# A change to a kernel

A Trainium2 kernel in Tile for eight cores. Each change is traced through the code before it is run; then its result is given, and at the end why.

## The inputs

From the reference program:

~~~python
D_MODEL = 1024
BATCH = 1
SEQ = 2048
DEPTH = 1
CHUNK = 64
D_MIX = D_MODEL
HEAD_DIM = 64
N_HEADS_A = 8
N_HEADS_B = 8
D_A = N_HEADS_A * HEAD_DIM
D_B = N_HEADS_B * HEAD_DIM
SG_BLOCK = 128
Q_BLOCK = 128
D_FF = 2816
CONV_W = 3
EPS = 1e-6
D_IN = 2 * D_A + 3 * D_B + N_HEADS_B
kernel_name = "hymba_gmlp_fox_convffn"
_drawn_inputs = setup_float32
def setup_float32(seed: int = 0) -> dict:
    key = jax.random.key(0)
    ks = jax.random.split(key, 14)
    L = DEPTH
    nrm = jax.random.normal
    return {
        "x": nrm(ks[0], (BATCH, SEQ, D_MODEL), jnp.float32),
        "norm_mix_g": 1.0 + 0.02 * nrm(ks[1], (L, D_MODEL), jnp.float32),
        "w_in": nrm(ks[2], (L, D_MODEL, D_IN), jnp.float32) * D_MODEL ** -0.5,
        "f_bias": 3.0 + 0.5 * nrm(ks[3], (L, N_HEADS_B), jnp.float32),
        "sg_ln_g": 1.0 + 0.02 * nrm(ks[4], (L, N_HEADS_A, HEAD_DIM), jnp.float32),
        "sg_w": nrm(ks[5], (L, N_HEADS_A, SG_BLOCK, SG_BLOCK), jnp.float32) * SG_BLOCK ** -0.5,
        "sg_b": 1.0 + 0.1 * nrm(ks[6], (L, N_HEADS_A, SG_BLOCK), jnp.float32),
        "w_out": nrm(ks[7], (L, D_MIX, D_MODEL), jnp.float32) * D_MIX ** -0.5,
        "norm_ffn_g": 1.0 + 0.02 * nrm(ks[8], (L, D_MODEL), jnp.float32),
        "w_up": nrm(ks[9], (L, D_MODEL, 2 * D_FF), jnp.float32) * D_MODEL ** -0.5,
        "w_conv": nrm(ks[10], (L, CONV_W, 2 * D_FF), jnp.float32) * CONV_W ** -0.5,
        "b_conv": 0.02 * nrm(ks[11], (L, 2 * D_FF), jnp.float32),
        "w_down": nrm(ks[12], (L, D_FF, D_MODEL), jnp.float32) * D_FF ** -0.5,
        "norm_final_g": 1.0 + 0.02 * nrm(ks[13], (D_MODEL,), jnp.float32),
    }
def setup_float32(seed=0):
    import zlib
    import numpy as np
    out = dict(_drawn_inputs(seed))
    spreads = {}
    factors = {'norm_mix_g': 3.347,
     'sg_ln_g': 7.966,
     'norm_ffn_g': 12.255,
     'b_conv': 24.799,
     'norm_final_g': 20.645,
     'sg_b': 2.865}
    for name, (base, spread) in spreads.items():
        noise = np.random.default_rng([zlib.crc32(name.encode()), seed]).standard_normal(out[name].shape)
        drawn = base * np.exp(spread * noise) if base else spread * noise
        out[name] = __import__('jax').numpy.asarray(drawn.astype(out[name].dtype))
    for name, factor in factors.items():
        out[name] = (out[name] * factor).astype(out[name].dtype)
    return out
def setup_inputs():
    return {k: jnp.asarray(v).astype(jnp.bfloat16) for k, v in setup_float32(0).items()}
~~~

## The kernel

This version passes the check below. Lines that stand in the diff are not repeated here, as marked.

~~~python
import numpy as np
import concourse.bass as bass
from concourse import mybir
BF = mybir.dt.bfloat16
F32 = mybir.dt.float32
AF = mybir.ActivationFunctionType
ALU = mybir.AluOpType
AX = mybir.AxisListType
NEG = -1.0e30
EPS = 1e-6
GROUPS = [list(range(8))]
NJ = 22
# ... lines 13 to 30 stand in the diff
    SYNC = mybir.DependencyInfo(mybir.DependencyClass.Sync, mybir.DependencyReason.DATA)
    def gate(dma, on):
        tc.add_manual_dep(dma.ins, on.ins.name, SYNC, reason="pace the weight loads")
    cpool_cm = tc.sbuf_pool(name="const", bufs=1)
    cpool = cpool_cm.__enter__()
    big_cm = tc.sbuf_pool(name="big", bufs=1)
# ... lines 37 to 44 stand in the diff
    w_up += [big.tile([128, 8, 2, 256], BF, name=f"w_up{c}", offset=LATE + 8192 * (c - 8)) for c in range(8, 11)]
    x2 = big.tile([128, 2, 1024], F32, name="x2", offset=X2)
    prm_a = cpool.tile([128, 24], F32, name="prm_a")
    prm_b = cpool.tile([128, 88], F32, name="prm_b")
    prm_c = cpool.tile([128, 88], F32, name="prm_c")
    gfin = cpool.tile([128, 1024], BF, name="gfin")
    eps = cpool.tile([128, 1], F32, name="eps")
    mhalf = cpool.tile([128, 2], F32, name="mhalf")
    h2T = cpool.tile([128, 8, 258], BF, name="h2T")
# ... lines 54 to 104 stand in the diff
        q_snd = big.tile([64, 8, 256], BF, name="q_snd", offset=LATE + 10272)
# ... lines 106 to 146 stand in the diff
                         start=(k == 0), stop=(k == 7))
        V.tensor_tensor(out=fa[:], in0=fps[:, 0:16].rearrange("p (m h) -> p m h", m=2),
                        in1=fb[:].unsqueeze(1).to_broadcast([128, 2, 8]), op=ALU.add)
        S.activation(out=fe[:], in_=fa[:], func=AF.Abs)
        S.activation(out=fe[:], in_=fe[:], func=AF.Exp, scale=-1.0)
        S.activation(out=fe[:], in_=fe[:], func=AF.Ln, bias=1.0)
# ... lines 153 to 165 stand in the diff
        r2 = sp.tile([24, 256], F32, name="r2")
        V.tensor_copy(out=ch[:], in_=cps[0:24, 0:256])
# ... lines 168 to 187 stand in the diff
                        src = ps[64 * e:64 * e + 64, (c - 1) * 256:(c + 1) * 256].rearrange("p (c t) -> p c t", c=2)
                        dst = sv[:, e, c - 1:c + 1, :]
                        if e == 0:
                            S.activation(out=dst, in_=src, func=AF.Copy, scale=0.125 if w == 0 else 1.0)
                        else:
                            V.tensor_scalar(out=dst, in0=src, scalar1=0.125 if w == 0 else 1.0, scalar2=None, op0=ALU.mult)
        with tc.collective(replica_groups=GROUPS, shared_outs=[qT[:], kT[:], vr[:]], sems=2) as cc:
            s_qk, s_v = cc.sems
            n = cc.remote_dma_broadcast_einops(
                kT[67:70, :].rearrange("p (r t) -> p r t", r=8), c_snd[:], remote_sem=s_qk, rearrange="R (S a) t -> S a R t")
            nv = cc.remote_dma_broadcast_einops(
                vr[:].rearrange("p (r m) d -> p r (m d)", r=8), v_snd[:].rearrange("p s m d -> p s (m d)"),
                remote_sem=s_v, rearrange="R p S f -> S p R f")
            n += cc.remote_dma_broadcast_einops(
                qT[0:64, :].rearrange("p (r t) -> p r t", r=8), q_snd[:], remote_sem=s_qk, rearrange="R p S f -> S p R f")
            n += cc.remote_dma_broadcast_einops(
# ... lines 204 to 388 stand in the diff
                    in0=tp[:, 512 * hh:512 * hh + 512].rearrange("p (k t) -> p k t", k=4),
# ... lines 390 to 403 stand in the diff
                              in_=halo_r[:].rearrange("p r f -> p (r f)")[:, bass.ds(pid * 16, 16)].rearrange("p (k t) -> p k t", k=8))
            acc = pp.tile([128, 1024], F32, name="acc", tag="acc", bufs=2)
            acts = []
            def down(j, at):
                for nn in range(2):
                    T.matmul(acc[:, nn * 512:(nn + 1) * 512], lhsT=at[:], rhs=w_dn[j // 2][:, j % 2, nn * 512:(nn + 1) * 512],
                             start=(j == 0), stop=(j == NJ - 1))
            for j in range(NJ):
                ps = pp.tile([128, 512], F32, name="up", tag="up", bufs=4)
                for a in range(2):
                    for k in range(8):
                        T.matmul(ps[:, a * 256:a * 256 + 130], lhsT=w_up[j // 2][:, k, a, (j % 2) * 128:(j % 2) * 128 + 128],
                                 rhs=h2T[:, k, m * 128:m * 128 + 130], start=(k == 0), stop=(k == 7))
                ts = []
                for a in range(2):
                    c = a * NJ + j
                    y = fp.tile([128, 128], F32, name=f"y{a}", tag=f"y{a}", bufs=3)
                    b0 = a * 256
                    S.activation(out=y[:], in_=ps[:, b0 + 2:b0 + 130], func=AF.Identity,
                                 bias=prm_c[:, 44 + c:45 + c], scale=prm_c[:, c:c + 1])
                    V.scalar_tensor_tensor(out=y[:], in0=ps[:, b0 + 1:b0 + 129], scalar=prm_b[:, 44 + c:45 + c], in1=y[:],
                                           op0=ALU.mult, op1=ALU.add)
                    z = fp.tile([128, 128], BF if a else F32, name=f"z{a}", tag=f"z{a}", bufs=3)
                    V.scalar_tensor_tensor(out=z[:], in0=ps[:, b0:b0 + 128], scalar=prm_b[:, c:c + 1], in1=y[:],
                                           op0=ALU.mult, op1=ALU.add)
                    ts.append(z)
                sg = fp.tile([128, 128], BF, name="sg", tag="sg", bufs=3)
                S.activation(out=sg[:], in_=ts[0][:], func=AF.Silu)
                at = fp.tile([128, 128], BF, name="at", tag="at", bufs=4)
                P.tensor_tensor(out=at[:], in0=sg[:], in1=ts[1][:], op=ALU.mult)
                acts.append(at)
                if j >= 2:
                    down(j - 2, acts[j - 2])
            down(NJ - 2, acts[NJ - 2])
            down(NJ - 1, acts[NJ - 1])
            x3 = fp.tile([128, 1024], F32, name="x3", tag="x3", bufs=2)
            jk = fp.tile([128, 1024], BF, name="jk", tag="jk", bufs=1)
            sf = fp.tile([128, 1], F32, name="sf", tag="sf", bufs=2)
            V.tensor_tensor(out=x3[:], in0=acc[:], in1=x2[:, m, :], op=ALU.add)
            S.activation(out=jk[:], in_=x3[:], func=AF.Square, accum_out=sf[:])
            V.tensor_scalar(out=sf[:], in0=sf[:], scalar1=1.0 / 1024, scalar2=EPS, op0=ALU.mult, op1=ALU.add)
            P.tensor_tensor(out=sf[:], in0=sf[:], in1=mhalf[:, 0:1], op=ALU.pow)
            y = fp.tile([128, 1024], BF, name="yo", tag="yo", bufs=2)
            V.scalar_tensor_tensor(out=y[:], in0=x3[:], scalar=sf[:], in1=gfin[:], op0=ALU.mult, op1=ALU.mult)
            with tc.collective(replica_groups=GROUPS, shared_outs=[o_all[m][:]], sems=1) as cc:
                (s_f,) = cc.sems
                n = cc.remote_dma_broadcast_einops(o_all[m][:], y[:], remote_sem=s_f, repeat="R p f -> S p R f")
                cc.wait_inc(s_f, n, acquire=[o_all[m][:]])
            nc.sync.dma_start(out=out[0].rearrange("(r m p) c -> m p r c", m=2, p=128)[m], in_=o_all[m][:])
    big_cm.__exit__(None, None, None)
    cpool_cm.__exit__(None, None, None)
~~~

## The check

Each version is built for the chip and then run in the instruction-level simulator with its race detector on. The run must end, and the outputs must be finite and agree with the reference within bounds. A version can fail by a data race, a semaphore race, a deadlock, NaN or inf, wrong values, a read of memory that it has not written, or a refusal by the build. The simulator fills memory that was never written with NaN and refuses most reads of bytes that still belong to an earlier tile. Tile gives a tile its slot at its first write; tiles of one tag take their slots in the order in which the code first writes them, while other ready work may be reordered; a deadlock over slots is found when the kernel is built. The race detector takes semaphore waits and drains, with what follows from them, as order. Queue order serves between TensorE's matmuls and transposes, except in the row-tile case below; on another engine it does not order a compute instruction's write after an earlier compute instruction's read, whatever the distance. It also counts as data races, when nothing orders them, two engines on one PSUM bank and 32-partition quadrant, reads included; two matmuls from different row tiles of one tiling mode into one bank and quadrant; and two Pool instructions in which different Q7 cores both read or both write the same 16 partitions, the cores being counted from each operand's start partition. A wait on an engine's compute instruction covers its earlier compute instructions. Most reads of SBUF or PSUM bytes last written under another tensor's name are refused, padding included.

## Change 1, to the kernel above

~~~diff
--- before.py
+++ after.py
@@ -13,18 +13,20 @@
 DFF = 2816
 def input_shard_spec():
     return {"x": (None, ("core_a", "core_b", "hbm"), None)}
-def _consts():
-    i = np.arange(128)
-    ident = np.eye(128, dtype=np.float32)
-    mask_ts = np.where(i[None, :] > i[:, None], NEG, 0.0).astype(np.float32)
-    mask_st = np.where(i[:, None] > i[None, :], NEG, 0.0).astype(np.float32)
-    negtri = np.where(i[:, None] <= i[None, :], -1.0, 0.0).astype(np.float32)
-    negone = -np.ones((128, 128), np.float32)
-    sel = np.zeros((128, 4), np.float32)
-    for a in range(3):
-        sel[:, a] = (i % 3 == a)
-    return np.concatenate([ident, mask_ts, mask_st, negtri, negone, sel], axis=1)
 def kernel(tc, ins, outs):
+    ET = mybir.EngineType
+    with tc.manual_schedule(engines={ET.PE, ET.Activation, ET.DVE, ET.SP}):
+        _kernel(tc, ins, outs)
+def _merge(a, b, lead=1):
+    n, res, done = max(len(a) - lead, 1), [], 0
+    for x, f in enumerate(a):
+        res.append(f)
+        if x + 1 >= lead:
+            upto = len(b) * (x + 2 - lead) // (n + 1)
+            res += b[done:upto]
+            done = max(done, upto)
+    return res + b[done:]
+def _kernel(tc, ins, outs):
     nc = tc.nc
     out = outs[0]
     V, S, P, T = nc.vector, nc.scalar, nc.gpsimd, nc.tensor
@@ -37,8 +39,9 @@
     big = big_cm.__enter__()
     WO, LATE, X2 = 45056, 45056 + 16384, 45056 + 16384 + 24576
     xs = cpool.tile([128, 2, 1024], BF, name="xs")
-    cf = cpool.tile([128, 644], F32, name="cf")
-    cb = cpool.tile([128, 384], BF, name="cb")
+    ident = cpool.tile([128, 128], BF, name="ident")
+    mask_ts = cpool.tile([128, 128], BF, name="mask_ts")
+    mask_st = cpool.tile([128, 128], BF, name="mask_st")
     w_out = big.tile([128, 8, 1024], BF, name="w_out", offset=WO)
     o_all = [big.tile([128, 8, 1024], BF, name=f"o_all{m}", offset=WO) for m in range(2)]
     w_up = [cpool.tile([128, 8, 2, 256], BF, name=f"w_up{c}") for c in range(8)]
@@ -54,51 +57,52 @@
     halo_s = cpool.tile([128, 16], BF, name="halo_s")
     halo_r = cpool.tile([128, 9, 16], BF, name="halo_r")
     w_vf = big.tile([128, 8, 520], BF, name="w_vf", offset=0)
-    w_qk = big.tile([128, 8, 1024], BF, name="w_qk", offset=8320)
-    w_ua = big.tile([128, 8, 1024], BF, name="w_ua", offset=8320 + 16384)
-    PT = [
-        big.tile([128, 16, 512], BF, name="PT0", offset=0),
-        big.tile([128, 12, 512], BF, name="PT1", offset=16384),
-    ]
+    w_qk = [big.tile([128, 8, 512], BF, name=f"w_qk{w}", offset=8320 + 8192 * w) for w in range(2)]
+    w_ua = [big.tile([128, 8, 512], BF, name=f"w_ua{w}", offset=8320 + 16384 + 8192 * w) for w in range(2)]
+    PT = [big.tile([128, 4096], BF, name=f"PT{e}", offset=8192 * e) for e in range(2)]
     w_dn = [big.tile([128, 2, 1024], BF, name=f"w_dn{c}", offset=4096 * c) for c in range(11)]
-    nc.sync.dma_start(out=xs[:, 0, :], in_=ins["x"][0, 0:128, :])
-    nc.scalar.dma_start(out=xs[:, 1, :], in_=ins["x"][0, 128:256, :])
-    ctab = nc.inline_tensor(_consts(), name="ctab")
-    nc.scalar.dma_start(out=cf[:], in_=ctab[:, :])
+    for m in range(2):
+        nc.sync.dma_start(out=xs[:, m, :], in_=ins["x"][0, m * 128:(m + 1) * 128, :])
     w_in = ins["w_in"][0].rearrange("(k p) c -> p k c", p=128)
     nc.sync.dma_start(out=w_vf[:], in_=w_in[:, :, 2048:2568])
+    for w in range(2):
+        nc.sync.dma_start(out=w_qk[w][:], in_=w_in[:, :, 1024 + 512 * w:1536 + 512 * w])
+    for w in (1, 0):
+        nc.sync.dma_start(out=w_ua[w][:], in_=w_in[:, :, 512 * w:512 * w + 512])
     with tc.sbuf_pool(name="st1", bufs=1) as sp, tc.psum_pool(name="psA", bufs=1) as pp:
-        def big_ps(name):
-            return pp.tile([128, 1024], F32, name=name, tag="S", bufs=3)
-        def sml_ps(name, dt=F32):
-            n = 512 if dt == F32 else 1024
-            return pp.tile([128, n], dt, name=name, tag="T", bufs=2)
+        def ps_a(name, dt=F32):
+            return pp.tile([128, 1024 if dt == F32 else 2048], dt, name=name, tag="A", bufs=2)
+        def ps_b(name):
+            return pp.tile([128, 512], F32, name=name, tag="B", bufs=2)
+        def ps_t(name, dt=F32):
+            return pp.tile([128, 512 if dt == F32 else 1024], dt, name=name, tag="T", bufs=2)
         prm_in_a = sp.tile([24, 128], BF, name="prm_in_a")
         prm_in_b = sp.tile([88, 128], BF, name="prm_in_b")
         prm_in_c = sp.tile([88, 128], BF, name="prm_in_c")
         fb = sp.tile([128, 8], BF, name="fb")
+        sel = sp.tile([24, 3], F32, name="sel")
+        ones = sp.tile([128, 128], F32, name="ones")
+        negtri = sp.tile([128, 128], F32, name="negtri")
+        negone = sp.tile([128, 128], F32, name="negone")
         lng = big.tile([128, 512], BF, name="lng", offset=LATE + 20544)
         sgw = big.tile([128, 8, 128], BF, name="sgw", offset=LATE + 21568)
         r8 = lambda ap: ap.rearrange("(k p) -> k p", p=128)
-        nc.scalar.dma_start(out=prm_in_a[0:8, :], in_=r8(ins["norm_mix_g"][0]))
-        nc.scalar.dma_start(out=prm_in_a[8:16, :], in_=r8(ins["norm_ffn_g"][0]))
-        nc.scalar.dma_start(out=prm_in_a[16:24, :], in_=ins["sg_b"][0])
-        nc.scalar.dma_start(out=fb[:], in_=ins["f_bias"][0].partition_broadcast(128))
-        for h in range(2):
-            nc.sync.dma_start(out=w_qk[:, 4 * h:4 * h + 4, :], in_=w_in[:, 4 * h:4 * h + 4, 1024:2048])
-        nc.scalar.dma_start(out=sgw[:], in_=ins["sg_w"][0].rearrange("h t s -> t h s"))
-        nc.scalar.dma_start(out=lng[:], in_=ins["sg_ln_g"][0].rearrange("h d -> (h d)").partition_broadcast(128))
-        for h in range(2):
-            nc.sync.dma_start(out=w_ua[:, 4 * h:4 * h + 4, :], in_=w_in[:, 4 * h:4 * h + 4, 0:1024])
-        nc.scalar.dma_start(out=prm_in_b[0:44, :], in_=r8(ins["w_conv"][0, 0]))
-        nc.scalar.dma_start(out=prm_in_b[44:88, :], in_=r8(ins["w_conv"][0, 1]))
-        nc.scalar.dma_start(out=prm_in_c[0:44, :], in_=r8(ins["w_conv"][0, 2]))
-        nc.scalar.dma_start(out=prm_in_c[44:88, :], in_=r8(ins["b_conv"][0]))
-        nc.scalar.dma_start(out=gfin[:], in_=ins["norm_final_g"][:].partition_broadcast(128))
         S.preload_act_table_set("natural_log_exp_and_others")
+        V.memset(ones[:], 1.0)
+        V.memset(negone[:], -1.0)
         V.memset(eps[:], EPS)
         V.memset(mhalf[:], -0.5)
-        V.memset(halo_r[:, 0, :], 0.0)
+        P.affine_select(out=ident[:], in_=ones[:], pattern=[[-1, 128]], compare_op=ALU.is_equal, fill=0.0, base=0,
+                        channel_multiplier=1)
+        P.dma_start(out=prm_in_a[0:8, :], in_=r8(ins["norm_mix_g"][0]))
+        P.dma_start(out=prm_in_a[8:16, :], in_=r8(ins["norm_ffn_g"][0]))
+        P.dma_start(out=prm_in_a[16:24, :], in_=ins["sg_b"][0])
+        P.dma_start(out=fb[:], in_=ins["f_bias"][0].partition_broadcast(128))
+        P.affine_select(out=negtri[:], in_=negone[:], pattern=[[1, 128]], compare_op=ALU.is_ge, fill=0.0, base=0,
+                        channel_multiplier=-1)
+        sel_np = (np.arange(24)[:, None] % 3 == np.arange(3)[None, :]).astype(np.float32)
+        P.dma_start(out=sel[:], in_=nc.inline_tensor(sel_np, name="sel_tab")[:, :])
+        P.dma_start(out=sgw[:], in_=ins["sg_w"][0].rearrange("h t s -> t h s"))
         qT = big.tile([128, 2048], BF, name="qT", offset=LATE)
         kT = big.tile([128, 2048], BF, name="kT", offset=LATE + 4096)
         vr = big.tile([128, 16, 65], BF, name="vr", offset=LATE + 8192)
@@ -106,41 +110,46 @@
         k_snd = big.tile([64, 8, 256], BF, name="k_snd", offset=LATE + 14368)
         c_snd = sp.tile([24, 256], BF, name="c_snd")
         v_snd = big.tile([128, 8, 2, 65], BF, name="v_snd", offset=LATE + 18464)
-        V.memset(qT[64:70, :], 1.0)
-        V.memset(qT[64:67, :], 0.0)
-        V.memset(kT[64:70, :], 1.0)
-        P.memset(v_snd[:], 1.0)
-        ident = cb[:, 0:128]
-        V.tensor_copy(out=cb[:], in_=cf[:, 0:384])
+        P.memset(qT[64:70, :], 1.0)
+        P.memset(qT[64:67, :], 0.0)
+        P.memset(kT[64:70, :], 1.0)
+        P.memset(v_snd[:, :, :, 64:65], 1.0)
+        zeros = sp.tile([128, 128], BF, name="zeros")
+        V.memset(zeros[:], 0.0)
+        V.memset(halo_r[:, 0, :], 0.0)
+        P.affine_select(out=mask_ts[:], in_=zeros[:], pattern=[[-1, 128]], compare_op=ALU.is_ge, fill=NEG, base=0,
+                        channel_multiplier=1)
+        P.affine_select(out=mask_st[:], in_=zeros[:], pattern=[[1, 128]], compare_op=ALU.is_ge, fill=NEG, base=0,
+                        channel_multiplier=-1)
         junk = sp.tile([128, 1024], BF, name="junk")
         ss = sp.tile([128, 2], F32, name="ss")
         rs = sp.tile([128, 2], F32, name="rs")
         xn = sp.tile([128, 2, 1024], BF, name="xn")
         hT = sp.tile([128, 8, 256], BF, name="hT")
+        tpa = ps_t("tpa", BF)
+        T.transpose(tpa[:, 0:24], prm_in_a[:], ident[0:24, 0:24])
         for m in range(2):
             S.activation(out=junk[:], in_=xs[:, m, :], func=AF.Square, accum_out=ss[:, m:m + 1])
             S.activation(out=rs[:, m:m + 1], in_=ss[:, m:m + 1], func=AF.Ln, bias=eps[:], scale=1.0 / 1024)
             S.activation(out=rs[:, m:m + 1], in_=rs[:, m:m + 1], func=AF.Exp, scale=-0.5)
+        for m in range(2):
             V.tensor_scalar(out=xn[:, m, :], in0=xs[:, m, :], scalar1=rs[:, m:m + 1], scalar2=None, op0=ALU.mult)
-        tpa = sml_ps("tpa", BF)
-        T.transpose(tpa[:, 0:24], prm_in_a[:], ident[0:24, 0:24])
-        V.tensor_copy(out=prm_a[:], in_=tpa[:, 0:24])
-        g_mix = prm_a[:, 0:8]
-        for m in range(2):
-            tp = sml_ps("tpx", BF)
+            if m == 0:
+                V.tensor_copy(out=prm_a[:], in_=tpa[:, 0:24])
+            tp = ps_b("tpx")[:].bitcast(BF)
             for k in range(8):
-                T.transpose(tp[:, k * 128:(k + 1) * 128], xn[:, m, k * 128:(k + 1) * 128], ident)
+                T.transpose(tp[:, k * 128:(k + 1) * 128], xn[:, m, k * 128:(k + 1) * 128], ident[:])
             for hh in range(2):
                 V.tensor_tensor(
                     out=hT[:, 4 * hh:4 * hh + 4, m * 128:(m + 1) * 128],
                     in0=tp[:, 512 * hh:512 * hh + 512].rearrange("p (k t) -> p k t", k=4),
-                    in1=g_mix[:, 4 * hh:4 * hh + 4].unsqueeze(2).to_broadcast([128, 4, 128]),
+                    in1=prm_a[:, 4 * hh:4 * hh + 4].unsqueeze(2).to_broadcast([128, 4, 128]),
                     op=ALU.mult,
                 )
         ls = sp.tile([128, 2, 8], F32, name="ls")
         fa = sp.tile([128, 2, 8], F32, name="fa")
         fe = sp.tile([128, 2, 8], F32, name="fe")
-        fps = sml_ps("fps")
+        fps = ps_t("fps")
         for m in range(2):
             for k in range(8):
                 T.matmul(fps[:, m * 8:m * 8 + 8], lhsT=hT[:, k, m * 128:(m + 1) * 128], rhs=w_vf[:, k, 512:520],
@@ -153,13 +162,17 @@
         V.scalar_tensor_tensor(out=ls[:], in0=fa[:], scalar=0.0, in1=fe[:], op0=ALU.min, op1=ALU.subtract)
         ls3 = sp.tile([128, 2, 8, 3], F32, name="ls3")
         V.tensor_copy(out=ls3[:], in_=ls[:].unsqueeze(3).to_broadcast([128, 2, 8, 3]))
-        negtri, negone = cf[:, 384:512], cf[:, 512:640]
-        cps = sml_ps("cps")
+        for m in range(2):
+            ps = ps_b("vps")
+            for k in range(8):
+                T.matmul(ps[:], lhsT=hT[:, k, m * 128:(m + 1) * 128], rhs=w_vf[:, k, 0:512], start=(k == 0), stop=(k == 7))
+            S.copy(out=v_snd[:, :, m, 0:64], in_=ps[:].rearrange("p (h d) -> p h d", h=8))
+        cps = ps_t("cps")
         l0 = ls3[:, 0].rearrange("p h a -> p (h a)")
         l1 = ls3[:, 1].rearrange("p h a -> p (h a)")
-        T.matmul(cps[0:24, 0:128], lhsT=l0, rhs=negtri, start=True, stop=True)
-        T.matmul(cps[0:24, 128:256], lhsT=l0, rhs=negone, start=True, stop=False)
-        T.matmul(cps[0:24, 128:256], lhsT=l1, rhs=negtri, start=False, stop=True)
+        T.matmul(cps[0:24, 0:128], lhsT=l0, rhs=negtri[:], start=True, stop=True)
+        T.matmul(cps[0:24, 128:256], lhsT=l0, rhs=negone[:], start=True, stop=False)
+        T.matmul(cps[0:24, 128:256], lhsT=l1, rhs=negtri[:], start=False, stop=True)
         ch = sp.tile([24, 256], BF, name="ch")
         cm = sp.tile([24, 256], BF, name="cm")
         r1 = sp.tile([24, 256], F32, name="r1")
@@ -168,20 +181,15 @@
         V.tensor_tensor(out=r1[:], in0=cps[0:24, 0:256], in1=ch[:], op=ALU.subtract)
         V.tensor_copy(out=cm[:], in_=r1[:])
         V.tensor_tensor(out=r2[:], in0=r1[:], in1=cm[:], op=ALU.subtract)
-        V.tensor_scalar(out=r1[:], in0=ch[:], scalar1=cf[0:24, 640:641], scalar2=None, op0=ALU.mult)
-        V.scalar_tensor_tensor(out=r1[:], in0=cm[:], scalar=cf[0:24, 641:642], in1=r1[:], op0=ALU.mult, op1=ALU.add)
-        V.scalar_tensor_tensor(out=c_snd[:], in0=r2[:], scalar=cf[0:24, 642:643], in1=r1[:], op0=ALU.mult, op1=ALU.add)
-        for m in range(2):
-            ps = sml_ps("vps")
-            for k in range(8):
-                T.matmul(ps[:], lhsT=hT[:, k, m * 128:(m + 1) * 128], rhs=w_vf[:, k, 0:512], start=(k == 0), stop=(k == 7))
-            S.copy(out=v_snd[:, :, m, 0:64], in_=ps[:].rearrange("p (h d) -> p h d", h=8))
+        V.tensor_scalar(out=r1[:], in0=ch[:], scalar1=sel[:, 0:1], scalar2=None, op0=ALU.mult)
+        V.scalar_tensor_tensor(out=r1[:], in0=cm[:], scalar=sel[:, 1:2], in1=r1[:], op0=ALU.mult, op1=ALU.add)
+        V.scalar_tensor_tensor(out=c_snd[:], in0=r2[:], scalar=sel[:, 2:3], in1=r1[:], op0=ALU.mult, op1=ALU.add)
         for w, snd in ((0, q_snd), (1, k_snd)):
-            ps = big_ps("qkps")
+            ps = ps_a("qkps")
             sv = snd[:].rearrange("p (c e) t -> p e c t", e=2)
             for c in range(4):
                 for k in range(8):
-                    T.matmul(ps[:, c * 256:(c + 1) * 256], lhsT=w_qk[:, k, w * 512 + c * 128:w * 512 + (c + 1) * 128],
+                    T.matmul(ps[:, c * 256:(c + 1) * 256], lhsT=w_qk[w][:, k, c * 128:(c + 1) * 128],
                              rhs=hT[:, k, :], start=(k == 0), stop=(k == 7))
                 if c % 2 == 1:
                     for e in range(2):
@@ -204,185 +212,234 @@
                 kT[0:64, :].rearrange("p (r t) -> p r t", r=8), k_snd[:], remote_sem=s_qk, rearrange="R p S f -> S p R f")
             cc.wait_inc(s_qk, n, acquire=[qT[:], kT[:]])
             cc.wait_inc(s_v, nv, acquire=[vr[:]])
+        P.dma_start(out=lng[:], in_=ins["sg_ln_g"][0].rearrange("h d -> (h d)").partition_broadcast(128))
+        P.dma_start(out=prm_in_b[0:44, :], in_=r8(ins["w_conv"][0, 0]))
+        P.dma_start(out=prm_in_b[44:88, :], in_=r8(ins["w_conv"][0, 1]))
+        P.dma_start(out=prm_in_c[0:44, :], in_=r8(ins["w_conv"][0, 2]))
+        P.dma_start(out=prm_in_c[44:88, :], in_=r8(ins["b_conv"][0]))
+        P.dma_start(out=gfin[:], in_=ins["norm_final_g"][:].partition_broadcast(128))
+        nm3 = sp.tile([128, 16, 128], BF, name="nm3")
+        P.memset(nm3[:], 0.0)
         u = sp.tile([128, 2, 512], BF, name="u")
         va = big.tile([128, 2, 512], F32, name="va", offset=X2)
         cen = big.tile([128, 2, 512], F32, name="cen", offset=X2 + 4096)
         vn = sp.tile([128, 2, 512], BF, name="vn")
         for half, dst in ((1, va), (0, u)):
-            ps = big_ps("uaps")
             for m in range(2):
+                ps = ps_b("uaps")
                 for k in range(8):
-                    T.matmul(ps[:, m * 512:(m + 1) * 512], lhsT=hT[:, k, m * 128:(m + 1) * 128],
-                             rhs=w_ua[:, k, half * 512:(half + 1) * 512], start=(k == 0), stop=(k == 7))
-                S.activation(out=dst[:, m, :], in_=ps[:, m * 512:(m + 1) * 512], func=AF.Gelu)
+                    T.matmul(ps[:], lhsT=hT[:, k, m * 128:(m + 1) * 128], rhs=w_ua[half][:, k, :], start=(k == 0), stop=(k == 7))
+                S.activation(out=dst[:, m, :], in_=ps[:], func=AF.Gelu)
+        S.preload_act_table_set("natural_log_exp_and_others")
         hv = lambda t: t[:].rearrange("p m (h d) -> p (m h) d", d=64)
         mu = sp.tile([128, 16], F32, name="mu")
         var = sp.tile([128, 16], F32, name="var")
+        wT = sp.tile([128, 8, 128], BF, name="wT")
         V.tensor_reduce(out=mu[:], in_=hv(va), axis=AX.X, op=ALU.add)
         V.tensor_scalar(out=mu[:], in0=mu[:], scalar1=1.0 / 64, scalar2=None, op0=ALU.mult)
-        V.tensor_tensor(out=hv(cen), in0=hv(va), in1=mu[:].unsqueeze(2).to_broadcast([128, 16, 64]), op=ALU.subtract)
+        P.tensor_tensor(out=hv(cen), in0=hv(va), in1=mu[:].unsqueeze(2).to_broadcast([128, 16, 64]), op=ALU.subtract)
         P.tensor_tensor(out=va[:], in0=cen[:], in1=cen[:], op=ALU.mult)
-        V.tensor_reduce(out=var[:], in_=hv(va), axis=AX.X, op=ALU.add)
-        S.activation(out=var[:], in_=var[:], func=AF.Ln, bias=eps[:], scale=1.0 / 64)
-        S.activation(out=var[:], in_=var[:], func=AF.Exp, scale=-0.5)
         P.tensor_tensor(out=cen[:], in0=cen[:], in1=lng[:].unsqueeze(1).to_broadcast([128, 2, 512]), op=ALU.mult)
-        V.tensor_tensor(out=hv(vn), in0=hv(cen), in1=var[:].unsqueeze(2).to_broadcast([128, 16, 64]), op=ALU.mult)
-        for src, dst in ((prm_in_b, prm_b), (prm_in_c, prm_c)):
-            tpb = sml_ps("tpb", BF)
-            T.transpose(tpb[:, 0:88], src[:], ident[0:88, 0:88])
-            S.copy(out=dst[:], in_=tpb[:, 0:88])
-        wT = sp.tile([128, 8, 128], BF, name="wT")
-        tpw = sml_ps("tpw", BF)
-        for h in range(8):
-            T.transpose(tpw[:, h * 128:(h + 1) * 128], sgw[:, h, :], ident)
-        S.copy(out=wT[:].rearrange("p h t -> p (h t)"), in_=tpw[:])
-        V.memset(wT[64:128, :, 0:64], 0.0)
-        mx = big_ps("mx")
-        outa = sp.tile([128, 2, 512], BF, name="outa")
-        for h in range(8):
-            T.matmul(mx[:, h * 128:(h + 1) * 128], lhsT=wT[:, h, :], rhs=vn[:, :, 64 * h:64 * h + 64], start=True, stop=True)
-            V.scalar_tensor_tensor(
-                out=outa[:, :, 64 * h:64 * h + 64], in0=mx[:, h * 128:(h + 1) * 128].rearrange("p (m d) -> p m d", m=2),
-                scalar=prm_a[:, 16 + h:17 + h], in1=u[:, :, 64 * h:64 * h + 64], op0=ALU.add, op1=ALU.mult)
-        mixT = sp.tile([128, 8, 256], BF, name="mixT")
-        for m in range(2):
-            tp = sml_ps("tpo", BF)
-            for k in range(4):
-                T.transpose(tp[:, k * 128:(k + 1) * 128], outa[:, m, k * 128:(k + 1) * 128], ident)
-            S.copy(out=mixT[:, 0:4, m * 128:(m + 1) * 128], in_=tp[:, 0:512].rearrange("p (k t) -> p k t", k=4))
+        def sg_var():
+            V.tensor_reduce(out=var[:], in_=hv(va), axis=AX.X, op=ALU.add)
+            S.activation(out=var[:], in_=var[:], func=AF.Ln, bias=eps[:], scale=1.0 / 64)
+            S.activation(out=var[:], in_=var[:], func=AF.Exp, scale=-0.5)
+            P.tensor_tensor(out=hv(vn), in0=hv(cen), in1=var[:].unsqueeze(2).to_broadcast([128, 16, 64]), op=ALU.mult)
+        def sg_wT():
+            tpw = ps_t("tpw", BF)
+            for h in range(8):
+                T.transpose(tpw[:, h * 128:(h + 1) * 128], sgw[:, h, :], ident[:])
+            V.tensor_copy(out=wT[:].rearrange("p h t -> p (h t)"), in_=tpw[:])
+            P.memset(wT[64:128, :, 0:64], 0.0)
+        def conv_prm():
+            tpb = ps_t("tpb", BF)
+            T.transpose(tpb[:, 0:88], prm_in_b[:], ident[0:88, 0:88])
+            T.transpose(tpb[:, 128:216], prm_in_c[:], ident[0:88, 0:88])
+            V.tensor_copy(out=prm_b[:], in_=tpb[:, 0:88])
+            V.tensor_copy(out=prm_c[:], in_=tpb[:, 128:216])
         pre = sp.tile([128, 8], F32, name="pre")
         tot = sp.tile([128, 8], F32, name="tot")
-        ones8 = sp.tile([128, 8], F32, name="ones8")
-        V.memset(ones8[:], 1.0)
-        V.memset(pre[:], 0.0)
+        selr = sp.tile([128, 128], F32, name="selr")
+        negO = sp.tile([128, 8], F32, name="negO")
+        negO16 = sp.tile([128, 8, 2], F32, name="negO16")
+        P.memset(pre[:], 0.0)
+        P.memset(selr[64:70, :], 1.0)
+        P.memset(selr[64:67, :], 0.0)
         V.tensor_copy(out=tot[64:70, :], in_=kT[64:70, :].rearrange("p (r t) -> p r t", r=8)[:, :, 255])
-        V.tensor_tensor_scan(out=pre[64:70, 1:8], data0=ones8[64:70, 0:7], data1=tot[64:70, 0:7], initial=0.0,
+        V.tensor_tensor_scan(out=pre[64:70, 1:8], data0=ones[64:70, 0:7], data1=tot[64:70, 0:7], initial=0.0,
                              op0=ALU.mult, op1=ALU.add)
-        selr = sp.tile([128, 128], F32, name="selr")
-        V.memset(selr[64:70, :], 1.0)
-        V.memset(selr[64:67, :], 0.0)
-        ops = sml_ps("ops")
+        ops = ps_t("ops")
         T.matmul(ops[:, 0:8], lhsT=selr[64:70, :], rhs=pre[64:70, :], start=True, stop=True)
-        negO = sp.tile([128, 8], F32, name="negO")
         V.tensor_copy(out=negO[:], in_=ops[:, 0:8])
-        negO16 = sp.tile([128, 8, 2], F32, name="negO16")
         V.tensor_copy(out=negO16[:], in_=negO[:].unsqueeze(2).to_broadcast([128, 8, 2]))
         nO16 = negO16[:].rearrange("p r m -> p (r m)")
-        nm3 = sp.tile([128, 4, 4, 128], BF, name="nm3")
-        P.memset(nm3[:], 0.0)
         o_snd = sp.tile([128, 16, 64], BF, name="o_snd")
-        mask_ts, mask_st = cb[:, 128:256], cb[:, 256:384]
         reduces = []
-        for G in range(4):
-            nm = sp.tile([128, 4], F32, name="nm", tag="nm", bufs=2)
-            for il in range(4):
-                i = 4 * G + il
-                pm = sp.tile([128, 16], F32, name="pm", tag="pm", bufs=2)
-                ncol = (i + 1) * 128
-                for c0 in range(0, ncol, 1024):
-                    c1 = min(c0 + 1024, ncol)
-                    ps = big_ps("p1")
-                    for d0 in range(c0, c1, 512):
-                        d1 = min(d0 + 512, c1)
-                        diag = d1 == ncol
-                        T.matmul(ps[:, d0 - c0:d1 - c0], lhsT=qT[0:70, i * 128:(i + 1) * 128], rhs=kT[0:70, d0:d1],
-                                 start=True, stop=not diag)
-                        if diag:
-                            T.matmul(ps[:, ncol - 128 - c0:ncol - c0], lhsT=ident, rhs=mask_ts, start=False, stop=True)
-                    nb = (c1 - c0) // 128
-                    r = V.tensor_reduce(out=pm[:, c0 // 128:c1 // 128],
-                                        in_=ps[:, 0:c1 - c0].rearrange("p (b s) -> p b s", b=nb), axis=AX.X, op=ALU.max)
-                    reduces.append((c1 - c0, r))
-                pj = sp.tile([128, 16], F32, name="pj", tag="pj", bufs=2)
-                V.tensor_tensor(out=pj[:, 0:i + 1], in0=pm[:, 0:i + 1], in1=nO16[:, 0:i + 1], op=ALU.add)
-                V.tensor_reduce(out=nm[:, il:il + 1], in_=pj[:, 0:i + 1], axis=AX.X, op=ALU.max, negate=True)
-            e1 = sp.tile([128, 4], F32, name="e1", tag="e1", bufs=2)
-            e2 = sp.tile([128, 4], F32, name="e2", tag="e2", bufs=2)
-            V.tensor_copy(out=nm3[:, G, :, 0], in_=nm[:])
-            V.tensor_tensor(out=e1[:], in0=nm[:], in1=nm3[:, G, :, 0], op=ALU.subtract)
-            V.tensor_copy(out=nm3[:, G, :, 1], in_=e1[:])
-            V.tensor_tensor(out=e2[:], in0=e1[:], in1=nm3[:, G, :, 1], op=ALU.subtract)
-            V.tensor_copy(out=nm3[:, G, :, 2], in_=e2[:])
-            tpm = sml_ps("tpm", BF)
-            for il in range(4):
-                T.transpose(tpm[:, il * 128:(il + 1) * 128], nm3[:, G, il, :], ident)
-            V.tensor_copy(out=qT[64:67, G * 512:(G + 1) * 512], in_=tpm[0:3, 0:512])
-            pt = PT[(G + 1) % 2]
-            for r in range(2 * G + 2):
-                ps = big_ps("p2")
-                for e in range(2):
-                    b = 2 * r + e
-                    t0 = max(b * 128, G * 512)
-                    diag = b >= 4 * G
-                    o0 = e * 512 + t0 - G * 512
-                    T.matmul(ps[:, o0:e * 512 + 512], lhsT=kT[0:70, b * 128:(b + 1) * 128], rhs=qT[0:70, t0:(G + 1) * 512],
+        def pass1(g):
+            pm = sp.tile([128, 2, 16], F32, name="pm", tag="pm", bufs=2)
+            P.memset(pm[:], NEG)
+            items = []
+            for il in range(2):
+                i = 2 * g + il
+                nblk = i + 1
+                cuts = [0, nblk] if nblk <= 8 else [0, (nblk + 1) // 2, nblk]
+                for b0, b1 in zip(cuts[:-1], cuts[1:]):
+                    items.append((il, i, b0, b1))
+            def chunk(il, i, b0, b1, last):
+                ps = ps_a("p1")
+                n = (b1 - b0) * 128
+                for d0 in range(0, n, 512):
+                    d1 = min(d0 + 512, n)
+                    diag = b1 == i + 1 and d1 == n
+                    T.matmul(ps[:, d0:d1], lhsT=qT[0:70, i * 128:(i + 1) * 128], rhs=kT[0:70, b0 * 128 + d0:b0 * 128 + d1],
                              start=True, stop=not diag)
                     if diag:
-                        T.matmul(ps[:, o0:o0 + 128], lhsT=ident, rhs=mask_st, start=False, stop=True)
-                    if diag:
-                        S.activation(out=pt[:, b, t0 - G * 512:512], in_=ps[:, o0:e * 512 + 512], func=AF.Exp,
-                                     bias=negO[:, r:r + 1])
-                if 2 * r < 4 * G:
-                    S.activation(out=pt[:, 2 * r:2 * r + 2, :], in_=ps[:].rearrange("p (b t) -> p b t", b=2), func=AF.Exp,
-                                 bias=negO[:, r:r + 1])
-            ov = sml_ps("ov")
-            for il in range(4):
-                i = 4 * G + il
-                for b in range(i + 1):
-                    T.matmul(ov[:, il * 65:il * 65 + 65], lhsT=pt[:, b, il * 128:(il + 1) * 128], rhs=vr[:, b, :],
-                             start=(b == 0), stop=(b == i))
-            rec = sp.tile([128, 4], F32, name="rec", tag="rec", bufs=2)
-            ov4 = ov[:, 0:260].rearrange("p (i d) -> p i d", i=4)
-            V.reciprocal(out=rec[:], in_=ov4[:, :, 64])
-            V.tensor_tensor(out=o_snd[:, 4 * G:4 * G + 4, :], in0=ov4[:, :, 0:64],
-                            in1=rec[:].unsqueeze(2).to_broadcast([128, 4, 64]), op=ALU.mult)
+                        T.matmul(ps[:, n - 128:n], lhsT=ident[:], rhs=mask_ts[:], start=False, stop=True)
+                r = V.tensor_reduce(out=pm[:, il, b0:b1], in_=ps[:, 0:n].rearrange("p (b s) -> p b s", s=128), axis=AX.X,
+                                    op=ALU.max)
+                reduces.append((n, r))
+                if last:
+                    nk = 2 * g + 2
+                    pj = sp.tile([128, 2, 16], F32, name="pj", tag="pj", bufs=2)
+                    nm = sp.tile([128, 2], F32, name="nm", tag="nm", bufs=2)
+                    V.tensor_tensor(out=pj[:, :, 0:nk], in0=pm[:, :, 0:nk],
+                                    in1=nO16[:, 0:nk].unsqueeze(1).to_broadcast([128, 2, nk]), op=ALU.add)
+                    V.tensor_reduce(out=nm[:], in_=pj[:, :, 0:nk], axis=AX.X, op=ALU.max, negate=True)
+                    V.tensor_copy(out=nm3[:, 2 * g:2 * g + 2, 0], in_=nm[:])
+                    V.tensor_tensor(out=nm3[:, 2 * g:2 * g + 2, 1], in0=nm[:], in1=nm3[:, 2 * g:2 * g + 2, 0], op=ALU.subtract)
+            return [lambda it=it, last=(x == len(items) - 1): chunk(*it, last) for x, it in enumerate(items)]
+        def rowmax(g):
+            tpm = ps_t("tpm", BF)
+            for il in range(2):
+                T.transpose(tpm[:, il * 128:(il + 1) * 128], nm3[:, 2 * g + il, :], ident[:])
+            V.tensor_copy(out=qT[64:66, g * 256:(g + 1) * 256], in_=tpm[0:2, 0:256])
+        def pass2(g):
+            pt = PT[g % 2]
+            def pair(r):
+                ps = ps_b("p2")
+                q0 = g * 256
+                if r < g:
+                    for e in range(2):
+                        b = 2 * r + e
+                        T.matmul(ps[:, e * 256:(e + 1) * 256], lhsT=kT[0:70, b * 128:(b + 1) * 128], rhs=qT[0:70, q0:q0 + 256],
+                                 start=True, stop=True)
+                    n = 512
+                else:
+                    b = 2 * r
+                    T.matmul(ps[:, 0:256], lhsT=kT[0:70, b * 128:(b + 1) * 128], rhs=qT[0:70, q0:q0 + 256], start=True, stop=False)
+                    T.matmul(ps[:, 0:128], lhsT=ident[:], rhs=mask_st[:], start=False, stop=True)
+                    T.matmul(ps[:, 256:384], lhsT=kT[0:70, (b + 1) * 128:(b + 2) * 128], rhs=qT[0:70, q0 + 128:q0 + 256],
+                             start=True, stop=False)
+                    T.matmul(ps[:, 256:384], lhsT=ident[:], rhs=mask_st[:], start=False, stop=True)
+                    n = 384
+                S.activation(out=pt[:, r * 512:r * 512 + n], in_=ps[:, 0:n], func=AF.Exp, bias=negO[:, r:r + 1])
+            return [lambda r=r: pair(r) for r in range(g + 1)]
+        def pv(g):
+            pt = PT[g % 2]
+            st = {}
+            def part(il, b0, b1):
+                if not st:
+                    st["ov"] = ps_t("ov")
+                ov = st["ov"]
+                i = 2 * g + il
+                for b in range(b0, b1):
+                    o0 = b * 256 + (il * 128 if b < 2 * g + 1 else 0)
+                    T.matmul(ov[:, il * 65:il * 65 + 65], lhsT=pt[:, o0:o0 + 128], rhs=vr[:, b, :], start=(b == 0), stop=(b == i))
+                if il == 1 and b1 == i + 1:
+                    rec = sp.tile([128, 2], F32, name="rec", tag="rec", bufs=2)
+                    ov2 = ov[:, 0:130].rearrange("p (i d) -> p i d", i=2)
+                    V.reciprocal(out=rec[:], in_=ov2[:, :, 64])
+                    V.tensor_tensor(out=o_snd[:, 2 * g:2 * g + 2, :], in0=ov2[:, :, 0:64],
+                                    in1=rec[:].unsqueeze(2).to_broadcast([128, 2, 64]), op=ALU.mult)
+            res = []
+            for il in range(2):
+                n = 2 * g + il + 1
+                res += [lambda il=il, b=b, n=n: part(il, b, min(b + 4, n)) for b in range(0, n, 4)]
+            return res
+        outa = sp.tile([128, 2, 512], BF, name="outa")
+        mixT = sp.tile([128, 8, 256], BF, name="mixT")
+        def sg_mix():
+            mx = ps_a("mx")
+            for h in range(8):
+                T.matmul(mx[:, h * 128:(h + 1) * 128], lhsT=wT[:, h, :], rhs=vn[:, :, 64 * h:64 * h + 64], start=True, stop=True)
+            for h in range(8):
+                V.scalar_tensor_tensor(
+                    out=outa[:, :, 64 * h:64 * h + 64], in0=mx[:, h * 128:(h + 1) * 128].rearrange("p (m d) -> p m d", m=2),
+                    scalar=prm_a[:, 16 + h:17 + h], in1=u[:, :, 64 * h:64 * h + 64], op0=ALU.add, op1=ALU.mult)
+        def sg_out():
+            tp = ps_a("tpo", BF)
+            for m in range(2):
+                for k in range(4):
+                    T.transpose(tp[:, m * 512 + k * 128:m * 512 + (k + 1) * 128], outa[:, m, k * 128:(k + 1) * 128], ident[:])
+            for m in range(2):
+                V.tensor_copy(out=mixT[:, 0:4, m * 128:(m + 1) * 128],
+                              in_=tp[:, m * 512:m * 512 + 512].rearrange("p (k t) -> p k t", k=4))
+        first = pass1(7)
+        for f in first + [sg_wT]:
+            f()
+        fill = {6: [conv_prm], 5: [sg_var], 0: [sg_mix, sg_out]}
+        for g in range(7, -1, -1):
+            ahead = (pass1(g - 1) if g else []) + fill.get(g, [])
+            p2, p3 = pass2(g), pv(g + 1) if g < 7 else []
+            rest = [lambda: rowmax(g)] + _merge(p2, p3, 1)
+            for f in _merge(ahead, rest, 1):
+                f()
+        for f in pv(0):
+            f()
+        up_g = ins["w_up"][0].rearrange("(k p) (a c) -> p k a c", p=128, a=2)
+        dn = ins["w_down"][0].rearrange("(j p) c -> p j c", p=128)
+        wo = ins["w_out"][0].rearrange("(k p) c -> p k c", p=128)
+        early = [(w_out[:, 2 * h:2 * h + 2, :], wo[:, 2 * h:2 * h + 2, :]) for h in range(4)]
+        ups = [[(w_up[c][:, :, a, :], up_g[:, :, a, 256 * c:256 * c + 256]) for a in range(2)] for c in range(11)]
+        n_early = 4
+        for c in range(n_early):
+            early += ups[c]
+        total = sum(cst for cst, _ in reduces)
+        acc, marks = 0, []
+        for cst, r in reduces:
+            marks.append((acc / total, r))
+            acc += cst
+        for li, (dst, src) in enumerate(early):
+            d = nc.sync.dma_start(out=dst, in_=src)
+            gate(d, [r for f, r in marks if f <= li / len(early)][-1])
         o_rcv = sp.tile([128, 2, 8, 64], BF, name="o_rcv")
         with tc.collective(replica_groups=GROUPS, shared_outs=[o_rcv[:]], sems=1) as cc:
             (s_o,) = cc.sems
             n = cc.remote_dma_broadcast_einops(
                 o_rcv[:], o_snd[:].rearrange("p (s m) d -> p s m d", s=8), remote_sem=s_o, rearrange="R p S m d -> S p m R d")
-            wt = cc.wait_inc(s_o, n, acquire=[o_rcv[:]])
-        up_g = ins["w_up"][0].rearrange("(k p) (a c) -> p k a c", p=128, a=2)
-        dn = ins["w_down"][0].rearrange("(j p) c -> p j c", p=128)
-        wo = ins["w_out"][0].rearrange("(k p) c -> p k c", p=128)
-        loads = [(w_out[:, 0:4, :], wo[:, 0:4, :]), (w_out[:, 4:8, :], wo[:, 4:8, :])]
-        for c in range(11):
-            for a in range(2):
-                loads.append((w_up[c][:, :, a, :], up_g[:, :, a, 256 * c:256 * c + 256]))
-        total = sum(cst for cst, _ in reduces)
-        acc, gi, n_gated = 0, 0, 18
-        marks = []
-        for cst, r in reduces:
-            marks.append((acc / total, r))
-            acc += cst
-        for li, (dst, src) in enumerate(loads):
-            d = nc.sync.dma_start(out=dst, in_=src)
-            frac = li / n_gated
-            if frac < 1.0:
-                on = [r for f, r in marks if f <= frac][-1]
-                gate(d, on)
-        for c in range(11):
-            nc.sync.dma_start(out=w_dn[c][:], in_=dn[:, 2 * c:2 * c + 2, :])
-        ss2 = sp.tile([128, 2], F32, name="ss2")
+            cc.wait_inc(s_o, n, acquire=[o_rcv[:]])
+        ss2 = sp.tile([128, 2, 2], F32, name="ss2")
         rs2 = sp.tile([128, 2], F32, name="rs2")
-        for m in (1, 0):
-            tp = sml_ps("tpo2", BF)
+        wps = [ps_a("wo") for _ in range(2)]
+        def proj(m, k0, k1):
+            for nn in range(2):
+                for k in range(k0, k1):
+                    T.matmul(wps[m][:, nn * 512:(nn + 1) * 512], lhsT=mixT[:, k, m * 128:(m + 1) * 128],
+                             rhs=w_out[:, k, nn * 512:(nn + 1) * 512], start=(k == 0), stop=(k == 7))
+        for m in range(2):
+            proj(m, 0, 4)
+        tp = ps_t("tpo2", BF)
+        for m in range(2):
             for k in range(4):
-                T.transpose(tp[:, k * 128:(k + 1) * 128], o_rcv[:, m, 2 * k:2 * k + 2, :].rearrange("p r d -> p (r d)"), ident)
-            V.tensor_copy(out=mixT[:, 4:8, m * 128:(m + 1) * 128], in_=tp[:, 0:512].rearrange("p (k t) -> p k t", k=4))
-            ps = big_ps("wo")
+                T.transpose(tp[:, m * 512 + k * 128:m * 512 + (k + 1) * 128],
+                            o_rcv[:, m, 2 * k:2 * k + 2, :].rearrange("p r d -> p (r d)"), ident[:])
+            arrive = V.tensor_copy(out=mixT[:, 4:8, m * 128:(m + 1) * 128],
+                                   in_=tp[:, m * 512:m * 512 + 512].rearrange("p (k t) -> p k t", k=4))
+        for m in range(2):
+            proj(m, 4, 8)
             for nn in range(2):
-                for k in range(8):
-                    T.matmul(ps[:, nn * 512:(nn + 1) * 512], lhsT=mixT[:, k, m * 128:(m + 1) * 128],
-                             rhs=w_out[:, k, nn * 512:(nn + 1) * 512], start=(k == 0), stop=(k == 7))
-            V.tensor_tensor(out=x2[:, m, :], in0=ps[:], in1=xs[:, m, :], op=ALU.add)
-            S.activation(out=junk[:], in_=x2[:, m, :], func=AF.Square, accum_out=ss2[:, m:m + 1])
-            S.activation(out=rs2[:, m:m + 1], in_=ss2[:, m:m + 1], func=AF.Ln, bias=eps[:], scale=1.0 / 1024)
+                c = slice(nn * 512, nn * 512 + 512)
+                V.tensor_tensor(out=x2[:, m, c], in0=wps[m][:, c], in1=xs[:, m, c], op=ALU.add)
+                S.activation(out=junk[:, c], in_=x2[:, m, c], func=AF.Square, accum_out=ss2[:, m, nn:nn + 1])
+            V.tensor_tensor(out=rs2[:, m:m + 1], in0=ss2[:, m, 0:1], in1=ss2[:, m, 1:2], op=ALU.add)
+            S.activation(out=rs2[:, m:m + 1], in_=rs2[:, m:m + 1], func=AF.Ln, bias=eps[:], scale=1.0 / 1024)
             S.activation(out=rs2[:, m:m + 1], in_=rs2[:, m:m + 1], func=AF.Exp, scale=-0.5)
+        S.preload_act_table_set("silu_and_others")
+        for m in range(2):
             V.tensor_scalar(out=xn[:, m, :], in0=x2[:, m, :], scalar1=rs2[:, m:m + 1], scalar2=None, op0=ALU.mult)
-            tp = sml_ps("tph", BF)
+            tp = ps_t("tph", BF)
             for k in range(8):
-                T.transpose(tp[:, k * 128:(k + 1) * 128], xn[:, m, k * 128:(k + 1) * 128], ident)
+                T.transpose(tp[:, k * 128:(k + 1) * 128], xn[:, m, k * 128:(k + 1) * 128], ident[:])
             for hh in range(2):
                 V.tensor_tensor(
                     out=h2T[:, 4 * hh:4 * hh + 4, 2 + m * 128:2 + (m + 1) * 128],
@@ -390,14 +447,22 @@
                     in1=prm_a[:, 8 + 4 * hh:12 + 4 * hh].unsqueeze(2).to_broadcast([128, 4, 128]),
                     op=ALU.mult,
                 )
-            if m == 1:
-                V.tensor_copy(out=halo_s[:].rearrange("p (k t) -> p k t", k=8), in_=h2T[:, :, 256:258])
-                with tc.collective(replica_groups=GROUPS, shared_outs=[halo_r[:]], sems=1) as cc:
-                    (s_h,) = cc.sems
-                    n = cc.remote_dma_broadcast_einops(halo_r[:, 1:9, :], halo_s[:], remote_sem=s_h, repeat="R p f -> S p R f")
-                    cc.wait_inc(s_h, n, acquire=[halo_r[:]])
+        P.tensor_copy(out=halo_s[:].rearrange("p (k t) -> p k t", k=8), in_=h2T[:, :, 256:258])
+        with tc.collective(replica_groups=GROUPS, shared_outs=[halo_r[:]], sems=1) as cc:
+            (s_h,) = cc.sems
+            n = cc.remote_dma_broadcast_einops(halo_r[:, 1:9, :], halo_s[:], remote_sem=s_h, repeat="R p f -> S p R f")
+            cc.wait_inc(s_h, n, acquire=[halo_r[:]])
+        late = []
+        for c in range(11):
+            if n_early + c < 11:
+                late += ups[n_early + c]
+            late.append((w_dn[c][:], dn[:, 2 * c:2 * c + 2, :]))
+        for li, (dst, src) in enumerate(late):
+            d = nc.sync.dma_start(out=dst, in_=src)
+            if li == 0:
+                gate(d, arrive)
     pid = nc.vector.partition_id()
-    with tc.sbuf_pool(name="ffn", bufs=1) as fp, tc.psum_pool(name="psB", bufs=1) as pp:
+    with tc.sbuf_pool(name="ffn", bufs=1, reuse_waits="tile") as fp, tc.psum_pool(name="psB", bufs=1, reuse_waits="tile") as pp:
         for m in (1, 0):
             if m == 0:
                 V.tensor_copy(out=h2T[:, :, 0:2],
~~~

### Trace

1. The diff, in its order.
 - `_consts` goes; `tc.manual_schedule` covers PE, Activation, DVE and SP; `_merge` is new.
 - `cf`/`cb` become `ident`, `mask_ts`, `mask_st`, `negtri`, `negone`, `ones`, `sel`, built by `P.affine_select`, memsets and a small table.
 - `w_qk`, `w_ua` are split in halves; `PT` becomes two flat 4096-element tiles.
 - PSUM tags become A (2 slots), B (2), T (2).
 - Small loads and several memsets move to Pool.
 - V projection moves before `cps`; gating math is cut into functions.
 - Attention runs in groups of 256 queries, g=7 down to 0, interleaved; the row maximum has two parts.
 - Weight loads split into `early` and `late`; the output projection is split over k; the halo send follows both m.
 - The FFN pools get `reuse_waits="tile"`.

2. Space. PSUM tag A is 1024 F32 = 2 banks × 2, B is 1 × 2, T is 1 × 2: 8 banks. The 2048-element BF `tpo` is 4096 B, also two banks. psB keeps `acc` 2×2 plus `up` 4×1 = 8. SBUF against the passing code: `cf` leaves (2576 B, 2592 padded); `cb`'s 768 B equals the three new tiles. st1 gains `sel` 32, `ones` 512 less `ones8` 32, `negtri` and `negone` 1024, `zeros` 256, `pm` and `pj` 256, and loses `e1`, `e2` 128: +1920. The net is −672 B, so the total shrinks. `big` offsets: `w_qk` 8320–24704, `w_ua` 24704–41088, below WO 45056. `PT` covers 0–16384, over dead `w_vf` and `w_qk`.

3. Are the constants right? `mask_ts`: p − i ≥ 0 keeps 0, else NEG, which is NEG where i > p as before. `mask_st`: i − p ≥ 0 keeps 0, so NEG where p > i. `negtri` keeps −1 where i ≥ p. `ident` keeps 1 at p = i. `sel` is rows % 3 over the 24 partitions read. All match the removed table.

4. Are `qT`/`kT` seeds complete? `P.memset(qT[64:70, :], 1.0)` and then `qT[64:67]` to 0: both start at partition 64, so the same Q7 core serves both and no different-core clash arises. `kT[64:70]` is 1.0 and the collective overwrites 67:70. `v_snd` column 64 comes from the memset and 0:64 from `S.copy`, so every byte sent is written.

5. `_merge` by hand. With lead 1 and len(a)=L>1, n = L−1 and `upto = len(b)*(x+1)//L`, so the last trip takes all of b. With L=1, n=1, half goes in and `res + b[done:]` adds the rest. `ahead` is never empty: g=0 has `[sg_mix, sg_out]`. `lambda: rowmax(g)` runs inside its own trip, so the late-bound g is right.

6. Pass 1. g=7, il=1: i=15, nblk=16, cuts 0, 8, 16; the last chunk has n=1024, d0=512, mask on columns 896:1024, inside the second bank. g=4, il=0: nblk=9, cuts 0, 5, 9, n=640 then 512; the mask lands on 384:512 after the start matmul. g=0, il=0: n=128. For il=0, `pm` block 2g+1 is never reduced; is it unwritten? `P.memset(pm[:], NEG)` fills it first, and NEG loses the maximum.

7. Does dropping the third split of the maximum change values? `qT` row 66 stays 0.0, so the shift is off by a tiny bf16 residue. The same shift multiplies numerator and the ones column of `vr`, and `reciprocal` divides it out. It cancels.

8. Could pass 1 read `qT` rows 64:66 after they hold a maximum? `rowmax(g)` writes columns 256g..256g+255; `pass1(g)` read those columns in the previous trip, and `pass1(g-1)` uses others. `rowmax(g)` reads `nm3` blocks 2g, 2g+1, written by the last chunk of `pass1(g)`; its other columns come from `P.memset(nm3[:], 0.0)`.

9. Pass 2 and the accumulate bits. In the diagonal pair: [0:256] start, mask on [0:128] without start; then [256:384] start clears the bank's bits, not data, and its mask follows. The first group is already complete, so nothing is lost; the Trainium skill's PSUM page states that `first_mm` clears bits and not data. Layout: r<g writes 512, r=g writes 384, so g=7 ends at 3968 of 4096. `pv` reads b·256 + il·128 for b<2g+1, and (2g+1)·256 for the last block, where only il=1 reads. Every byte read was written.

10. `ov`: il=0 finishes (b==i) before il=1's start clears bits in that bank. `PT[g%2]` was last read by `pv(g+2)`, whose parts ran in the previous trip, and Tile tracks the WAR.

11. Slots under fixed order. T: at g=6, `tpm` is copied out, `ov(7)` is live and `tpb` may come in: two slots suffice. A: each chunk is freed by a DVE reduce issued with it; `mx` and `tpo` precede both `wo` tiles. B: tpx, vps, uaps, p2 are freed by DVE or ScalarE work that depends on nothing later. `sg_var` on ScalarE waits for Pool's `va`, which waits for `mu`; no backward edge. No cycle shows.

12. `proj(m,0,4)` starts four banks, transposes go to a T bank, then `proj(m,4,8)` adds without start. No start touches those four banks between, so the bits hold. `mixT[:, 0:4]` comes from `sg_out`, 4:8 from the copies before.

13. DMA queue. SP runs x, w_in parts, `early` gated on reduces (12 loads; first mark 0), then `late` gated on `arrive`. `w_up[8..10]` and `w_dn` overwrite `kT`, `PT`, `lng`, `sgw`; their readers precede `arrive` or are tracked. Gate edges go from DVE to SP only, and no reduce needs these loads.

14. Bank sharing: S and V read `qkps` on partitions 0–63 and 64–127, different quadrants. `mx` is written entirely before DVE reads. `selr` (partitions 64:70) is another row tile than `tpa`'s, but `tpa` was evacuated before its slot is reused. `ones[64:70]` and `tot[64:70]` start in one quadrant.

15. `halo_s` on Pool reads SBUF, legal. `h2T[:, :, 0:2]` is still written before m=0 reads it. The inner behaviour of `reuse_waits="tile"` and `manual_schedule` is not printed; nothing printed shows a missing order.

16. Weighing: no fault follows. The riskiest new access is the interleaved `PT`/`qT` rewriting, closed by `pt = PT[g % 2]` with `pv(g + 1)` one trip behind and column-disjoint `rowmax`. A pass is forecast, with the residue on builder options.

Verdict before the run: it passes the check (chance of passing: 75 in 100).

### Result

The version passed the check.

## Why change 1 passed

A near version read memory that it had not written, or went out of bounds:

~~~text
concourse.bass_interp.WorkerFailure: Worker process crashed during simulation: 1 (exit code 1), 2 (exit code 1), 3 (exit code 1), 4 (exit code 1), 5 (exit code 1), 6 (exit code 1), 7 (exit code 1), 8 (exit code 1)
Worker 1 raised RuntimeError: Attempt to read data for sbuf tensor w_out_106 (id: 10) accessed memory that's uninitialized
(The other workers' errors are in this exception's `raised`, and on stderr.)
~~~

From that version to this one:

~~~diff
--- before.py
+++ after.py
@@ -387,4 +387,20 @@
         for f in pv(0):
             f()
+        up_g = ins["w_up"][0].rearrange("(k p) (a c) -> p k a c", p=128, a=2)
+        dn = ins["w_down"][0].rearrange("(j p) c -> p j c", p=128)
+        wo = ins["w_out"][0].rearrange("(k p) c -> p k c", p=128)
+        early = [(w_out[:, 2 * h:2 * h + 2, :], wo[:, 2 * h:2 * h + 2, :]) for h in range(4)]
+        ups = [[(w_up[c][:, :, a, :], up_g[:, :, a, 256 * c:256 * c + 256]) for a in range(2)] for c in range(11)]
+        n_early = 4
+        for c in range(n_early):
+            early += ups[c]
+        total = sum(cst for cst, _ in reduces)
+        acc, marks = 0, []
+        for cst, r in reduces:
+            marks.append((acc / total, r))
+            acc += cst
+        for li, (dst, src) in enumerate(early):
+            d = nc.sync.dma_start(out=dst, in_=src)
+            gate(d, [r for f, r in marks if f <= li / len(early)][-1])
         o_rcv = sp.tile([128, 2, 8, 64], BF, name="o_rcv")
         with tc.collective(replica_groups=GROUPS, shared_outs=[o_rcv[:]], sems=1) as cc:
@@ -437,20 +453,4 @@
             n = cc.remote_dma_broadcast_einops(halo_r[:, 1:9, :], halo_s[:], remote_sem=s_h, repeat="R p f -> S p R f")
             cc.wait_inc(s_h, n, acquire=[halo_r[:]])
-        up_g = ins["w_up"][0].rearrange("(k p) (a c) -> p k a c", p=128, a=2)
-        dn = ins["w_down"][0].rearrange("(j p) c -> p j c", p=128)
-        wo = ins["w_out"][0].rearrange("(k p) c -> p k c", p=128)
-        early = [(w_out[:, 2 * h:2 * h + 2, :], wo[:, 2 * h:2 * h + 2, :]) for h in range(4)]
-        ups = [[(w_up[c][:, :, a, :], up_g[:, :, a, 256 * c:256 * c + 256]) for a in range(2)] for c in range(11)]
-        n_early = 4
-        for c in range(n_early):
-            early += ups[c]
-        total = sum(cst for cst, _ in reduces)
-        acc, marks = 0, []
-        for cst, r in reduces:
-            marks.append((acc / total, r))
-            acc += cst
-        for li, (dst, src) in enumerate(early):
-            d = nc.sync.dma_start(out=dst, in_=src)
-            gate(d, [r for f, r in marks if f <= li / len(early)][-1])
         late = []
         for c in range(11):
~~~

The easiest place to break is the early read of `w_out`. The change now projects the first half of `k` by `proj(m, 0, 4)` before the attention outputs are transposed, so the first read of `w_out` moves up in the code.

What keeps it right is that `early = [(w_out[:, 2 * h:2 * h + 2, :], ...)` and its `nc.sync.dma_start(out=dst, in_=src)` loop stand after `pv(0)` and before `proj`. Tile derives RAW and WAR edges from the accesses in the order in which the code issues them, so the matmuls wait for these four writes. The `gate` edges only pace the loads: they wait on reduces, which need none of these loads.

In the near version the same block stood after the halo collective, past every `proj` call. There the matmuls had no earlier write to wait for, and the loads became later writes. The message fits: "Attempt to read data for sbuf tensor w_out_106 ... uninitialized". It names the tensor, and the only instructions in the code that read `w_out` are the `proj` matmuls. The move is the whole difference between the two versions. The rule comes from Tile's tracking of accesses and from the check's refusal of unwritten bytes. `w_up` and `w_dn` are read only in the later FFN part, after either placement.

The trace in hindsight. The forecast was right, but no step examined the decisive order. Step 13 counts the "`early` gated on reduces (12 loads; first mark 0)", which is correct: 4 of `w_out` and 8 of `w_up`. Step 12 follows the PSUM bits of `proj`. Neither asks who writes `w_out` before `proj(m, 0, 4)` reads it, and step 16 ranks `PT`/`qT` as riskiest instead.

Step 15 left `reuse_waits="tile"` and `manual_schedule` open; the pass settles them for this build and simulator run only. A chip run is not run.

To carry over. When a change splits a matmul so that part of it runs earlier, check that the loads of each weight it reads stand before the new first read in the code, because Tile makes a read wait only for writes issued before it.
